# A change to a kernel

A Trainium2 kernel in Tile. Each change is traced through the code before it is run; then its result is given, and at the end why.

## The inputs

From the reference program:

~~~python
D_MODEL = 1024
BATCH = 1
SEQ = 1024
DEPTH = 1
RWKV_HEADS = 8
RWKV_HD = 64
RWKV_W = RWKV_HEADS * RWKV_HD
DECAY_LORA = 64
ICLR_LORA = 64
VRES_LORA = 32
GATE_LORA = 128
LNX_EPS = 64e-5
SB_HEADS = 8
SB_HD = 64
SB_W = SB_HEADS * SB_HD
SB_BLOCK = 128
MEM_LEN = 256
MEM_HEADS = 4
MEM_HD = 128
MEM_W = MEM_HEADS * MEM_HD
N_BRANCH = 3
BRANCH_W = 512
D_FF = 2816
CONV_W = 3
NORM_EPS = 1e-6
RWKV_SPLITS = (RWKV_W, RWKV_W, RWKV_W, DECAY_LORA, ICLR_LORA, GATE_LORA)
RWKV_COLS = sum(RWKV_SPLITS)
IN_COLS = RWKV_COLS + 3 * SB_W + MEM_W + N_BRANCH * D_MODEL
kernel_name = "hybrid_rwkv7_stickbreak_memxattn_convffn"
~~~

The reference program's inputs, by name, type and shape:

~~~text
x: float32 [1, 1024, 1024]
mem: float32 [1, 256, 1024]
norm1_g: float32 [1, 1024]
w_in: float32 [1, 1024, 6912]
shift_mu: float32 [1, 1792]
decay_w0: float32 [1, 512]
decay_w2: float32 [1, 64, 512]
iclr_a0: float32 [1, 512]
iclr_a2: float32 [1, 64, 512]
gate_g2: float32 [1, 128, 512]
k_k: float32 [1, 512]
k_a: float32 [1, 512]
r_k: float32 [1, 8, 64]
lnx_g: float32 [1, 512]
lnx_b: float32 [1, 512]
vres_v0: float32 [0, 512]
vres_v1: float32 [0, 512, 32]
vres_v2: float32 [0, 32, 512]
sb_q_norm_g: float32 [1, 64]
sb_k_norm_g: float32 [1, 64]
mem_norm_g: float32 [1, 1024]
w_mem_kv: float32 [1, 1024, 1024]
mem_q_norm_g: float32 [1, 128]
mem_k_norm_g: float32 [1, 128]
w_branch: float32 [1, 3, 512, 1024]
w_out: float32 [1, 1024, 1024]
norm2_g: float32 [1, 1024]
w_up: float32 [1, 1024, 5632]
conv_w: float32 [1, 3, 5632]
conv_b: float32 [1, 5632]
w_down: float32 [1, 2816, 1024]
~~~

## The kernel

This version passes the check below. Parts that the changes do not touch are left out, as marked.

~~~python
import functools
import itertools
import math
from contextlib import ExitStack
import numpy as np
import concourse.bass as bass
import concourse.tile as tile
from concourse import mybir
from concourse._compat import with_exitstack
F32 = mybir.dt.float32
F32R = mybir.dt.float32r
BF16 = mybir.dt.bfloat16
# ... lines 13 to 15 left out
T = 1024
# ... lines 17 to 19 left out
NG = NC // 2
# ... lines 21 to 26 left out
PCOLS = {}
# ... lines 28 to 38 left out
for _name, _w in (("ident", 128), ("blk", 128), ("ones", 128), ("mm", 128), ("ind", 2)):
# ... lines 40 to 42 left out
class Trunk:
    def __init__(self, ctx, tc, I, out):
        self.ctx, self.tc, self.nc, self.I, self.out = ctx, tc, tc.nc, I, out
# ... lines 46 to 49 left out
    def nm(self, s):
        self.uid += 1
        return f"{s}_{self.uid}"
    def t4(self, tag="w4", dt=F32, n=1024):
        pool = self.pool_a if tag in ("A", "it") else self.pool_w
        return pool.tile([128, n], dt, name=self.nm(tag), tag=tag, bufs=self.bufs_w[tag])
    def ps(self, tag="g"):
        return self.pool_ps.tile([128, 512], F32, name=self.nm(tag), tag=tag, bufs=self.bufs_p[tag])
    def small(self, tag, shape, dt=F32, bufs=2):
        return self.pool_s.tile(shape, dt, name=self.nm(tag), tag=tag, bufs=bufs)
    def par(self, name, i=0, n=1):
        o, _ = PCOLS[name]
        return self.params[:, o + i : o + i + n]
    def load_w(self, src, after=None):
# ... lines 64 to 87 left out
    def mm3(self, outs, w, x, first, last):
        for pi, (a, b) in enumerate(((0, 0), (0, 1), (1, 0))):
            for h, o in enumerate(outs):
                self.mmul(o, w[a], x[b][h], start=(first and pi == 0), stop=(last and pi == 2))
    def proj(self, src):
        w = self.split_w(src)
        out = [self.ps("mm"), self.ps("mm")]
# ... lines 95 to 98 left out
    def transpose(self, out, in_):
        n = in_.shape[0]
        self.pinned(self.nc.tensor.transpose(out, in_, self.ident[:n, :n]))
    def pinned(self, ins):
        if self.pin:
            self.tc.keep_in_program_order(ins)
            if self.strict:
                self.behind(ins, self.last_fixed.get(ins.ins.engine))
            self.last_fixed[ins.ins.engine] = ins
        return ins
# ... lines 109 to 113 left out
    def mmul(self, *a, **k):
        self.pinned(self.nc.tensor.matmul(*a, **k))
    def colsum(self, out, sq, ones, start=True, stop=True):
        for q in (0, 64):
            self.mmul(out[q : q + 64], sq[:, q : q + 64], ones, start=start, stop=stop)
    def setup(self):
        nc, tc = self.nc, self.tc
        E = self.ctx.enter_context
        self.pool_c = E(tc.tile_pool(name="const", bufs=1))
        self.bufs_p = {"mm": 4, "g": 4}
        self.pool_ps = E(tc.tile_pool(name="psum", bufs=4, space=bass.MemoryType.PSUM))
        self.pool_d = E(tc.tile_pool(name="dram", bufs=1, space=bass.MemoryType.DRAM))
        self.pool_wt = E(tc.tile_pool(name="weights", bufs=2))
# ... lines 127 to 133 left out
        self.ident, self.blk, self.ones = kon("ident"), kon("blk"), kon("ones")
        self.mm_mask, self.ind = kon("mm"), kon("ind")
# ... lines 136 to 138 left out
        self.td = self.pool_d.tile([2, NG, 2, 64, 2, 128], F32, name="td")
        self.yd = self.pool_d.tile([3, 4, 128, 1024], F32, name="yd")
# ... lines 141 to 147 left out
    def consts(self):
        nc = self.nc
        self.half = self.pool_c.tile([128, 16], F32, name="half")
        nc.vector.memset(self.half, -0.5)
# ... lines 152 to 158 left out
    def rsqrt(self, out, ss, n, scale, eps, fixed=False):
# ... lines 160 to 164 left out
        nc.gpsimd.tensor_tensor(out, t[:, :n], self.half[:, :n], ALU.pow)
    def startup(self):
# ... lines 167 to 171 left out
        pi = self.ps("g")
        for _ in range(13):
            self.mmul(pi, idle[:, :128], idle[:, :512], start=True, stop=True)
# ... lines 175 to 179 left out
        def load_x():
            k = len(xr)
            xr.append(load(nc.sync, self.t4("at"), self.I["xT"][k * 128 : (k + 1) * 128, :]))
# ... lines 183 to 250 left out
        pps = [[self.ps(t), self.ps(t)] for t in ("mm", "mm", "g")]
        opened = set()
        def product(k, i, parts=((0, 0), (0, 1), (1, 0))):
            ks = slice(k * 128, (k + 1) * 128)
            for a, b in parts:
                for h, o in enumerate(pps[i]):
                    self.mmul(o, ws[i][a][:, ks], self.xin(k)[b][h], start=i not in opened, stop=(k == 7 and (a, b) == (1, 0)))
# ... lines 258 to 274 left out
        return self.shifted(4, "at", pps[2])
    def row_norm(self, sq):
        nc = self.nc
        pst = self.ps("g")
# ... lines 279 to 288 left out
        self.rex = self.t4("at")
        for j in range(8):
            nc.scalar.activation(self.rex[:, j * 128 : (j + 1) * 128], self.ones, AF.Copy, scale=self.rsc[:, j : j + 1])
    def row_spread(self):
        for h, pt in enumerate(self.bcast_heads(self.rex)):
            self.nc.scalar.activation(self.rbc[:, h * 512 : (h + 1) * 512], pt, AF.Copy)
# ... lines 295 to 309 left out
    def finish_tails(self):
        while self.tails:
            self.tails.pop(0)()
# ... lines 313 to 322 left out
    def bcast_heads(self, ex):
        out = []
        for h in range(2):
            pt = self.ps("g")
            for j in range(4):
                self.transpose(pt[:, j * 128 : (j + 1) * 128], ex[:, (h * 4 + j) * 128 : (h * 4 + j + 1) * 128])
            out.append(pt)
        return out
    def head_ss(self, sq):
        nc = self.nc
        pst = self.ps("g")
# ... lines 334 to 343 left out
    def shift_item(self, ti, out, name):
        w = self.split_w(self.I["w_in"][ti])
        yield
        pp = [self.ps("mm"), self.ps("mm")]
# ... lines 348 to 355 left out
        out.append(self.shifted(ti, "at", pp))
# ... lines 357 to 361 left out
    def rwkv_prep(self, p, krv, need):
# ... lines 363 to 369 left out
        if p == 0:
            for _ in range(6):
# ... lines 372 to 375 left out
        for hs in halves:
            pa, pu = self.ps("g"), self.ps("g")
            self.mmul(pa, lora[64:128, cs], wa[64:128, hs], start=True, stop=True)
            self.mmul(pu, lora[0:64, cs], wa[0:64, hs], start=True, stop=True)
            act(a[:, hs], pa, AF.Sigmoid, bias=self.par("a0", p))
            act(su[:, hs], pu, AF.Sigmoid, bias=self.par("w0", p))
# ... lines 382 to 384 left out
        act(kp, a, AF.Identity, scale=self.par("k_a", p), bias=self.omka[:, p : p + 1])
        yield
        yield
        cc = Q = su
        self.pinned(nc.vector.tensor_tensor_scan(cc, self.seg, su, 0.0, ALU.mult, ALU.add))
# ... lines 390 to 396 left out
        nc.gpsimd.tensor_tensor(inv, mx, self.half[:, :16], ALU.pow)
        g = self.t4("qk")
        for hs in halves:
            pgh = self.ps("g")
            self.mmul(pgh, lora[:, 512 + p * 128 : 512 + (p + 1) * 128], self.sg[:, hs], start=True, stop=True)
            act(g[:, hs], pgh, AF.Copy)
        act(P, cc, AF.Exp, scale=-EXPM, bias=self.offs[:, 0:1])
        pc = self.pc[p]
        act(pc, cc.rearrange("p (c s) -> p c s", c=NC)[:, :, 63], AF.Exp, scale=-EXPM)
        act(Q, cc, AF.Exp, scale=EXPM, bias=self.offs[:, 1:2])
        for _ in range(3):
# ... lines 408 to 413 left out
        for h, hs in enumerate(halves):
            pt = self.ps("g")
            for j in range(4):
                self.transpose(pt[:, j * 128 : (j + 1) * 128], v[:, (h * 4 + j) * 128 : (h * 4 + j + 1) * 128])
            act(vt[:, hs], pt, AF.Copy)
# ... lines 419 to 430 left out
        for hs in halves:
            pbs.append(self.ps("g"))
            self.mmul(pbs[-1], self.blk, rk[:, hs], start=True, stop=True)
        for hs, bc in zip(halves, bcs):
# ... lines 435 to 437 left out
        def chain(h, out):
            hs = halves[h]
            bk, ra = self.t4("qk"), self.t4("qk")
            out.extend((bk, ra))
            bk4, ra4 = (x.rearrange("p (c u s) -> p c u s", c=8, u=2) for x in (bk, ra))
# ... lines 443 to 445 left out
            self.spill(p, h, 0, ra, nc.sync)
# ... lines 447 to 452 left out
        def gram(h, bk, ra):
            pms = []
            for f in range(2):
                pm = [self.ps("g"), self.ps("g")]
                for c in range(4):
                    o = (f * 4 + c) * 128
                    for h2 in range(2):
                        q = slice(h2 * 64, h2 * 64 + 64)
                        self.mmul(pm[h2][:, c * 128 : (c + 1) * 128], bk[q, o : o + 128], ra[q, o : o + 128], start=True, stop=True)
                pms.append(pm)
            for f, pm in enumerate(pms):
                mt = self.t4("at")
# ... lines 465 to 471 left out
                for h2 in range(2):
                    i0 = p * 32 + h2 * 16 + h * 8 + f * 4
                    nc.sync.dma_start(self.mad[i0 : i0 + 4].rearrange("c s t -> s c t"), mt4[64 - h2 * 64 : 128 - h2 * 64, :, h2, 64:128])
# ... lines 475 to 482 left out
        def turned(h, bp):
            bt = self.t4("at")
            for f in range(2):
                pt = self.ps("g")
                for c in range(4):
                    self.transpose(pt[:, c * 128 : (c + 1) * 128], bp[:, (f * 4 + c) * 128 : (f * 4 + c + 1) * 128])
                act(bt[:, f * 512 : (f + 1) * 512], pt, AF.Copy)
            self.spill(p, h, 256, bt, nc.scalar)
# ... lines 491 to 493 left out
        bp = decayed(0, u0[0])
        for hs, pb in zip(halves, pbs):
            tt(bon[:, hs], pb, v[:, hs], ALU.mult)
        yield
        stt(bon, bon, self.par("lnx_b", p), g, ALU.add, ALU.mult)
        act(g, g, AF.Copy, scale=self.par("lnx_g", p))
        nc.sync.dma_start(self.ggd[p, 1], bon)
        nc.scalar.dma_start(self.ggd[p, 0], g)
        yield
        yield from gram(0, *u0)
        rest = chain(1, u1)
        next(rest)
        yield
        turned(0, bp)
        next(rest)
        yield
        next(rest)
        yield
        bp = decayed(1, u1[0])
        yield
        yield
        yield from gram(1, *u1)
        yield
        turned(1, bp)
        nc.gpsimd.dma_start(self.inst[p * 32 : p * 32 + 32], self.mad[p * 32 : p * 32 + 32])
        yield
    def inverse(self):
        nc = self.nc
        X = self.inst
        for s in range(1, 63):
            n = 63 - s
            tmp = self.t4("it")
            tv = tmp[:, : s * n].rearrange("p (j t) -> p j t", j=s)
            self.pinned(nc.vector.tensor_tensor(tv, X[:, 0:s, s : s + 1].to_broadcast([128, s, n]), X[:, s : s + 1, s + 1 : 64].to_broadcast([128, s, n]), ALU.mult))
            yield
            self.pinned(nc.vector.tensor_tensor(X[:, 0:s, s + 1 : 64], X[:, 0:s, s + 1 : 64], tv, ALU.add))
            yield
        nc.vector.memset(X.rearrange("p s t -> p (s t)")[:, 0 : 64 * 64 : 65], 1.0)
        for p in range(4):
# ... lines 533 to 539 stand in the diff
        nc = self.nc
        self.y = [self.t4("qk") for _ in range(4)]
        uv, v1 = self.t4("ys", n=512), self.t4("v1", n=256)
        U = [uv[:, :256], uv[:, 256:]]
        nc.gpsimd.memset(U[0], 0.0)
        hq = [slice(0, 64), slice(64, 128)]
        heads = [(p, h2) for p in range(4) for h2 in range(2)]
        Ls, VTs, Vs = {}, {}, {}
        norm = iter(())
        def load(g, p, what="LV"):
            if "L" in what:
                last = (g * 4 + p) % 8 == 7
                Ls[g, p] = self.t4("it", n=1080)[:, :1024] if last else self.t4("at")
                nc.sync.dma_start(Ls[g, p], self.scr[p, g])
            if "V" in what and p % 2 == 0:
                V2 = Vs[g, p // 2] = self.t4("qk")
                for h2 in range(2):
                    nc.sync.dma_start(V2[hq[h2], h2 * 256 : h2 * 256 + 256], self.vd[p // 2, h2, g].rearrange("s c i -> s (c i)"))
                nc.sync.dma_start(V2[:, 512:768], self.td[p // 2, g].rearrange("h s p i -> (h s) (p i)"))
                for i in range(2):
                    VTs[g, p + i] = [V2[:, h2 * 256 + i * 128 : h2 * 256 + i * 128 + 128] for h2 in range(2)], V2[:, 512 + i * 128 : 640 + i * 128]
        for p in range(4):
            load(0, p, "L")
        yield
        for p in range(0, 4, 2):
            load(0, p, "V")
        yield
# ... lines 567 to 574 stand in the diff
            us = []
            for p in range(4):
                L, (V, TT) = Ls[g, p], VTs[g, p]
                us.append((
                    U[c % 2][:, col[p]], L[:, cc * 128 : (cc + 1) * 128], L[:, 256 + cc * 128 : 256 + (cc + 1) * 128],
                    L[:, 512 + cc * 256 : 512 + (cc + 1) * 256], [v[:, cc * 64 : (cc + 1) * 64] for v in V],
                    TT[:, cc * 64 : (cc + 1) * 64]))
            return us
# ... lines 583 to 605 stand in the diff
                    four(U[1 - c % 2]), four(U[c % 2]), self.pcs[:, :, c : c + 1].to_broadcast([128, 4, 64]), ALU.mult))
            yield
            next(norm, None)
# ... lines 609 to 626 stand in the diff
            if cc and g + 2 < NG:
                for p in range(4):
                    load(g + 2, p)
            for _ in range(2):
                next(norm, None)
            if c in (3, 7, 11, 13, 15):
                for _ in norm:
                    pass
                norm = self.norm_part(*{3: (0, 2), 7: (2, 4), 11: (4, 6), 13: (6, 7), 15: (7, 8)}[c])
                next(norm)
            if c == 13:
                self.gs = [self.load_gg(p) for p in range(2)]
            yield
        for _ in range(3):
            next(norm)
        self.norm = norm
    def norm_part(self, g0, g1):
        nc = self.nc
        nm, vs = self.small("hn", [128, 16]), self.small("hn", [128, 16])
        nh = 2 * (g1 - g0)
        ys = [y[:, g0 * 128 : g1 * 128] for y in self.y]
        for p, y in enumerate(ys):
            self.pinned(nc.vector.tensor_reduce(nm[:, p * nh : (p + 1) * nh], y.rearrange("p (g i) -> p g i", i=64), AX.X, ALU.add))
        self.pinned(nc.vector.tensor_scalar(nm[:, : 4 * nh], nm[:, : 4 * nh], -1.0 / 64, None, ALU.mult))
        yield
        groups = [(y[:, j * 64 : (j + 1) * 64], p * nh + j) for p, y in enumerate(ys) for j in range(nh)]
        for i in range(0, 4 * nh, 4):
            for y, j in groups[i : i + 4]:
                junk = self.small("jk", [128, 80], bufs=1)[:, :64]
                self.pinned(nc.scalar.activation(junk, y, AF.Square, bias=nm[:, j : j + 1], accum_out=vs[:, j : j + 1]))
            yield
        rs = self.small("hf", [128, 16], bufs=4)
        self.rsqrt(rs[:, : 4 * nh], vs[:, : 4 * nh], 4 * nh, 1.0 / 64, 64e-5, g0 == 7)
        yield
        for _ in range(0 if g0 == 7 else 3 if nh == 4 else 2):
            yield
        for i in range(2):
            for y, j in groups[i * 2 * nh : (i + 1) * 2 * nh]:
                self.pinned(nc.vector.tensor_scalar(y, y, nm[:, j : j + 1], rs[:, j : j + 1], ALU.add, ALU.mult))
            yield
    def group_norm(self):
        nc = self.nc
        gs = self.gs + [self.load_gg(2), self.load_gg(3, True)]
        hl = [(self.t4("qk", F32R), self.t4("A", F32R)) for _ in range(4)]
        self.yhl = hl
        def turn(p, h):
            hs, (gg, bg), y = slice(h * 512, (h + 1) * 512), gs[p], self.y[p]
            pt = self.ps("g")
            for j in range(4):
                self.transpose(pt[:, j * 128 : (j + 1) * 128], y[:, (h * 4 + j) * 128 : (h * 4 + j + 1) * 128])
            nc.vector.tensor_tensor(gg[:, hs], pt, gg[:, hs], ALU.mult)
# ... lines 678 to 691 left out
        for _ in range(4):
# ... lines 693 to 697 left out
    def load_gg(self, p, last=False):
        gg, bg = self.t4("at"), self.t4("it", n=1080)[:, :1024] if last else self.t4("at")
# ... lines 700 to 702 left out
    def sb_v(self):
# ... lines 704 to 706 left out
        def item(jg, kt):
            hi, lo = self.split_w(self.I["w_v"][kt])
            yield
            if kt == 0:
                out[jg] = [self.ps("mm") for _ in range(4)]
            def mm(kk, j):
# ... lines 713 to 715 left out
                for pi, (a, b) in enumerate(((self.xhi, hi), (self.xlo, hi), (self.xhi, lo))):
                    self.mmul(out[jg][j], a[k][:, js], b[:, w], start=(k == 0 and pi == 0), stop=(k == 7 and pi == 2))
            for i in range(4):
                for e in range(2):
                    if kt == 3:
                        mm(e, i)
                    else:
                        mm(i // 2, i % 2 * 2 + e)
                if kt == 3:
                    jj = jg * 4 + i
                    if i % 2 == 0:
                        raw = self.t4("at" if jg else "w4")
                    nc.scalar.activation(raw[:, (jj % 2) * 512 : (jj % 2 + 1) * 512], out[jg][i], AF.Copy, scale=self.rsc[:, jj : jj + 1])
                    if i % 2:
                        b = jj // 2 * 256 + 1
                        nc.scalar.dma_start(self.vsd[b : b + 256].rearrange("(e s) c -> s e c", e=2), raw.rearrange("s (e c) -> s e c", e=2))
                        self.raw.append(raw)
                if i == 2:
                    self.finish_tails()
                    self.settle()
                yield
        return [item(jg, kt) for jg in range(2) for kt in range(4)]
    def differ(self):
        nc = self.nc
        vl8 = self.t4("ys", n=512)
        self.smask = self.t4("at")
        nc.gpsimd.memset(self.smask[:, :896], 0.0)
        nc.sync.dma_start(self.smask[:, 896:], self.I["sb"])
        for i in range(4):
            v = self.t4("A")
            nc.sync.dma_start(v.rearrange("s (e c) -> s e c", e=2), self.vsd[i * 256 : i * 256 + 256].rearrange("(e s) c -> s e c", e=2))
            self.v.append(v)
        nc.sync.dma_start(vl8[0:8], self.vsd[128 : T + 1 : 128])
        self.vlast = vl8
    def difference(self, i):
        self.pinned(self.nc.vector.tensor_tensor(self.v[i], self.v[i], self.raw[i], ALU.subtract))
    def spread_last(self):
        nc, vl8 = self.nc, self.vlast
        self.vlast = self.small("jk", [128, 80], bufs=1)[:, :32]
# ... lines 755 to 761 stand in the diff
        n = 8 * nh
        t = self.small("hn", [128, 16])
        v3 = lambda x: x[:, :n].rearrange("p (j h) -> p j h", j=8)
        b3 = lambda x: x.unsqueeze(2).to_broadcast([128, 8, nh])
        nc.vector.tensor_tensor(v3(t), v3(pst), b3(self.rsc2), ALU.mult)
        f = self.small("hf", [128, 16], bufs=4)
        self.rsqrt(f[:, :n], t[:, :n], n, 1.0 / (width * fold * fold), 1e-6 / (fold * fold))
        if neg is not None:
            nc.gpsimd.tensor_tensor(v3(neg), v3(f), b3(self.rscn), ALU.mult)
            return neg
        nc.gpsimd.tensor_tensor(v3(f), v3(f), b3(self.rsc), ALU.mult)
        return f
    def proj_item(self, src, fin, hook={}):
        w = self.split_w(src)
        yield
        out = [self.ps("mm"), self.ps("mm")]
        for k in range(8):
            ks = slice(k * 128, (k + 1) * 128)
            self.mm3(out, [a[:, ks] for a in w], self.xin(k), k == 0, k == 7)
            if k == 4:
                self.close_gates()
            if k in hook:
                hook[k]()
            if k < 7 or self.strict:
                yield
        fin(out)
        if not self.strict:
            yield
    def close_gates(self):
        while self.open_gates:
            self.open_gates.pop(0)()
    def stream(self, items):
        gens = [i for i in items if not callable(i)]
        started = [0]
        def start(n):
            while started[0] <= min(n, len(gens) - 1):
                next(gens[started[0]])
                started[0] += 1
# ... lines 800 to 825 left out
        st = {}
# ... lines 827 to 870 left out
            st["f"] = self.head_norm(self.head_ss(st["q"][0]), 2, SBD, SBD ** -0.5, nf)
        w = self.I["w_in"]
        hooks = {1: lambda: k_split(1), 3: q_ss, 4: lambda: q_split(0), 6: lambda: q_split(1)}
        kq = {4: k_bc, 5: lambda: k_split(0)} if p else {5: k_bc, 6: lambda: k_split(0)}
        kh = {} if p else {k: functools.partial(self.difference, k - 3) for k in (3, 4, 5, 6)}
        return self.proj_item(w[18 + p], k_fin, kh), k_ss, self.proj_item(w[14 + p], q_fin, kq), hooks
    def sb_attn(self, qk, need):
        nc = self.nc
        units = [(p, half, h2, half * 4 + bb) for p in range(4) for h2 in range(2) for half in range(2) for bb in range(4)]
        st = {}
        def front(u):
            p, half, h2, b = units[u]
            need(f"sb{p}")
            S, K, KL, nf = qk[p]
            W = (b + 1) * 128
            ts = slice(b * 128, (b + 1) * 128)
            sn = self.t4("at", n=1024)
            for w0 in range(0, W, 512):
                w1 = min(w0 + 512, W)
                pz = self.ps("g")
                self.mmul(pz[:, : w1 - w0], S[h2][:, ts], K[h2][:, w0:w1], start=True, stop=False)
                self.mmul(pz[:, : w1 - w0], S[h2][:, ts], KL[h2][:, w0:w1], start=False, stop=True)
                i = 2 * b + h2
                self.pinned(nc.scalar.activation(sn[:, w0:w1], pz[:, : w1 - w0], AF.Sigmoid, scale=nf[:, i : i + 1]))
            st[u] = sn
        def weigh(u):
            W = (units[u][3] + 1) * 128
            sn = st[u]
            self.pinned(nc.vector.tensor_tensor_scan(sn[:, :W][:, ::-1], sn[:, :W][:, ::-1], self.smask[:, 1024 - W :][:, ::-1], 1.0, ALU.mult, ALU.max))
        def mid(u):
            b = units[u][3]
            W = (b + 1) * 128
            at, sn = self.t4("at"), st[u]
            st[u] = at
            for w0 in range(0, W, 512):
                w1 = min(w0 + 512, W)
                pt = self.ps("g")
                for o in range(w0, w1, 128):
# ... lines 909 to 941 stand in the diff
                    back(u - 6)
                if u < len(units):
                    front(u)
                yield
            elif u < len(units):
                front(u)
            if 2 <= u < len(units) + 2:
                mid(u - 2)
            if u < len(units):
                weigh(u)
            yield
            if u % 2:
                yield
    def mem_kv(self):
        nc = self.nc
        mhi, mlo, sqs, st = [], [], [], {}
        def load():
            i = len(sqs)
            st["raw"] = self.t4()
            nc.sync.dma_start(st["raw"], self.I["memT"][:, i * 1024 : (i + 1) * 1024])
        def prep():
            i = len(sqs)
            raw, sq = st.pop("raw"), self.t4()
            hi, lo = self.t4("qk", F32R), self.t4("qk", F32R)
            self.pinned(nc.scalar.activation(sq, raw, AF.Square))
            for kk in range(4):
                ks = slice(kk * 256, (kk + 1) * 256)
                g = self.par("memg", i * 4 + kk)
                self.pinned(nc.scalar.activation(hi[:, ks], raw[:, ks], AF.Copy, scale=g))
                nc.vector.scalar_tensor_tensor(lo[:, ks], raw[:, ks], g, hi[:, ks].bitcast(F32), ALU.mult, ALU.subtract)
            mhi.append(hi)
            mlo.append(lo)
            sqs.append(sq)
        def ss(j):
            if j == 0:
                st["ss"] = self.ps("g")
            pst = st["ss"]
            for k in range(8):
# ... lines 980 to 991 left out
        def mv(kt):
            whi, wlo = self.split_w(self.I["w_mv"][kt])
            yield
            if kt == 0:
                st["pv"] = [self.ps("mm"), self.ps("mm")]
            pv = st["pv"]
            for kk in range(2):
                k = kt * 2 + kk
                ws = slice(kk * 512, (kk + 1) * 512)
                for j in range(2):
                    js = slice(j * 128, (j + 1) * 128)
                    for pi, (a, w) in enumerate(((mhi, whi), (mlo, whi), (mhi, wlo))):
                        self.mmul(pv[j], mx(a, k, js), w[:, ws], start=(k == 0 and pi == 0), stop=(k == 7 and pi == 2))
# ... lines 1005 to 1012 left out
        def mk(h):
            w = self.split_w(self.I["w_mk"][h])
            yield
            if h == 0:
                st["k"] = self.t4("at"), self.t4("at")
            sq, kr = st["k"]
            hs = slice(h * 256, (h + 1) * 256)
            pk = self.ps("mm")[:, :256]
# ... lines 1021 to 1029 left out
        def behind(n, gen, f):
            for i, _ in enumerate(gen):
# ... lines 1032 to 1037 left out
    def mem_kss(self):
        nc = self.nc
        sq, kr, rm, rm2 = self.mk
        pst = self.ps("g")
# ... lines 1042 to 1055 left out
    def mem_kbc(self):
        nc = self.nc
        kr, ex = self.mk
        for i in range(2):
            hs = slice(i * 512, (i + 1) * 512)
            pt = self.ps("g")
            for j in range(4):
                self.transpose(pt[:, j * 128 : (j + 1) * 128], ex[:, (i * 4 + j) * 128 : (i * 4 + j + 1) * 128])
            nc.vector.tensor_tensor(kr[:, hs], kr[:, hs], pt, ALU.mult)
        self.vm = self.t4("at")
# ... lines 1066 to 1074 left out
    def mem_q(self, h, out, hook):
        nc = self.nc
        st = []
# ... lines 1078 to 1086 left out
        def ss():
            sq, qhi, qlo = st
            pst = self.ps("g")
# ... lines 1090 to 1093 left out
    def mem_attn(self, mq, need):
# ... lines 1095 to 1097 left out
        def front(v):
# ... lines 1099 to 1101 left out
            e = self.t4("at")
            sm = self.small("sm", [128, 4])
            for b2 in range(2):
                pz = self.ps("g")
# ... lines 1106 to 1110 left out
                self.pinned(nc.vector.tensor_reduce(mxt, pz.rearrange("p (u m) -> p u m", u=2), AX.X, ALU.max))
# ... lines 1112 to 1114 left out
                for u in range(2):
                    o = (b2 * 2 + u) * 256
                    self.pinned(nc.scalar.activation(
                        e[:, o : o + 256], pz[:, u * 256 : (u + 1) * 256], AF.Exp, bias=nb[:, u : u + 1],
# ... lines 1119 to 1124 left out
        def mid(v):
            e, pT, pL = es[v], self.t4("at", F32R), self.t4("at", F32R)
            for j in range(2):
                pt = self.ps("g")
                for b in range(4):
                    self.transpose(pt[:, b * 128 : (b + 1) * 128], e[:, b * 256 + j * 128 : b * 256 + (j + 1) * 128])
                js = slice(j * 512, (j + 1) * 512)
                self.pinned(nc.scalar.activation(pT[:, js], pt, AF.Copy))
                self.pinned(nc.vector.tensor_tensor(pL[:, js], pt, pT[:, js].bitcast(F32), ALU.subtract))
            es[v] = pT, pL
        def back(v):
            h, i = units[v]
            pT = es.pop(v)
            y = self.t4("ys", n=512)
            py = self.ps("mm")
            for j in range(2):
                o = j * 512 + h * 128
                self.mm3([py], [t[:, o : o + 128] for t in self.vm], [[t[:, j * 512 : (j + 1) * 512]] for t in pT], j == 0, j == 1)
            self.pinned(nc.scalar.activation(y, py, AF.Copy))
            nc.scalar.dma_start(self.yd[2, h, :, i * 512 : (i + 1) * 512], y)
# ... lines 1145 to 1153 left out
    def load_y(self, b, st):
        nc = self.nc
        ys, out = [], []
        st["y"] = out
        def first():
            for k in range(4):
                ys.append(self.t4("A", F32R))
                nc.sync.dma_start(ys[k].bitcast(F32), self.yd[b, k])
        def split(k):
            if k == 0:
                st["hi"] = self.pool_a.tile([128, 4, 1024], F32R, name=self.nm("yhi"), tag="inst")
            hi, y = st["hi"][:, k], ys[k]
# ... lines 1166 to 1172 left out
    def branch_item(self, b, d, st, first):
# ... lines 1174 to 1183 left out
        pp = [self.ps("mm"), self.ps("mm")]
# ... lines 1185 to 1189 left out
        g = st.pop(("g", d))
# ... lines 1191 to 1197 left out
        st = {}
# ... lines 1199 to 1205 left out
    def load_wo(self, k):
        slots = ["qk"] * 4 + ["at"] * 4 + ["it", "sp"] + ["qk"] * 4 + ["at"] * 2
        hl = [self.pool_l.tile([128, 1024], F32R, name="wo_sp", tag="sp", bufs=1) if s == "sp" else self.t4(s, F32R) for s in slots[2 * k : 2 * k + 2]]
        self.wo.append(self.split_raw(self.load_w(self.I["w_out"][k], self.last_go if k > 3 else None), *hl, k > 3))
    def branch_last(self):
# ... lines 1211 to 1215 left out
        self.mg0 = [[mg(f"mg0_{i}_{k}", [128, 2, 512]) for k in range(4)] for i in range(2)]
        self.mg1 = [[[mg(f"mg1_{i}_{t}_{k}", [128, 4, 256]) for k in range(2)] for t in range(2)] for i in range(2)]
        rest = []
        go = {}
        def load(d):
            if d < 8:
                go[d] = self.t4("at"), self.t4()
# ... lines 1223 to 1225 left out
        for d in range(8):
# ... lines 1227 to 1229 left out
            g, o = go.pop(d)
            pp = [self.ps("mm"), self.ps("mm")]
            if d == 0:
                for h in range(2):
                    for i, (a, b) in enumerate(((0, 0), (1, 0), (0, 1))):
                        for k in range(4):
                            self.mmul(pp[h], w[a][:, k * 256 : k * 256 + 128], y[k][b][:, h * 512 : (h + 1) * 512],
# ... lines 1237 to 1245 left out
            while rest:
                rest.pop(0)()
            for h in range(2):
# ... lines 1249 to 1254 left out
                for hi, lo, ts in parts:
                    nc.scalar.activation(hi, g[:, ts], AF.Copy)
                    rest.append(lambda lo=lo, x=g[:, ts], hi=hi: self.pinned(nc.vector.tensor_tensor(lo, x, hi.bitcast(F32), ALU.subtract)))
        while rest:
            rest.pop(0)()
        self.pin = False
    def out_proj(self):
# ... lines 1262 to 1266 left out
        raw1 = [self.t4("A").rearrange("p (k t) -> p k t", k=2) for _ in range(4)]
        def mm(tts, hooks={}):
            pp = [[self.ps("mm"), self.ps("mm")] for _ in tts]
            for k in range(8):
                for tt, o in zip(tts, pp):
# ... lines 1272 to 1299 left out
        def spread(tt, sq):
            tl = slice((tt % 4) * 128, (tt % 4 + 1) * 128)
            for kb in range(2):
                pt = self.ps("g")
                for kk in range(4):
                    k = kb * 4 + kk
                    self.transpose(pt[:, kk * 128 : (kk + 1) * 128], sq[:, k * 128 : (k + 1) * 128])
                for kk in range(4):
                    k = kb * 4 + kk
                    dst = raw0[:, k, tl] if tt < 4 else raw1[k // 2][:, k % 2, tl]
                    src = pt[:, kk * 128 : (kk + 1) * 128]
                    if kk < 2:
                        self.pinned(nc.scalar.activation(dst, src, AF.Copy, scale=self.par("g2", k)))
                    else:
                        self.pinned(nc.vector.tensor_scalar(dst, src, self.par("g2", k), None, ALU.mult))
        def halves(j):
            return [raw0[:, 2 * j : 2 * j + 2], raw0[:, 4 + 2 * j : 6 + 2 * j], raw1[j], raw1[2 + j]]
        def sums(t0, t1, parts=(0, 1)):
            ts = slice(t0, t1)
            tt = lambda *a: self.pinned(nc.vector.tensor_tensor(*a, ALU.subtract))
            for part in parts:
                for j in range(2):
                    b11, b21, b12, b22 = (x[:, :, ts] for x in halves(j))
                    if part == 0:
                        tt(b11, b12, b11)
                        tt(t2[j][:, :, ts], b22, b11)
                    else:
                        tt(b12, b22, b12)
                        tt(b21, t2[j][:, :, ts], b21)
        def high(name, src, ts=slice(0, 512), js=(0, 1)):
            for j in js:
                self.pinned(nc.scalar.activation(self.B[name][0][j][:, :, ts], src[j][:, :, ts], AF.Copy))
        def low(name, src, eng, ts=slice(0, 512), js=(0, 1)):
            for j in js:
                hi, lo = self.B[name][0][j][:, :, ts], self.B[name][1][j][:, :, ts]
                self.pinned(eng.tensor_tensor(lo, src[j][:, :, ts], hi.bitcast(F32), ALU.subtract))
        def operand(name, pool, tag, **kw):
            self.B[name] = [[pool.tile([128, 2, 512], F32R, name=f"B{name}_{i}_{j}", tag=tag, **kw) for j in range(2)] for i in range(2)]
        def late(tt):
            spread(tt, sqs.pop(tt))
# ... lines 1340 to 1353 left out
        t2 = [self.pool_wt.tile([128, 2, 512], F32, name=self.nm("t2"), tag="wr", bufs=2) for _ in range(2)]
# ... lines 1355 to 1371 left out
        first = mm((0, 1))
        w1 = weights(0, "at")
        for tt in range(2):
            sqs[tt] = norm(tt, first[tt])
        for tt in range(2, 8):
            self.pin = tt == 7
            pp = mm((tt,), {3: (0,), 6: (1,)} if tt == 2 else {4: (tt - 1,)})[0]
# ... lines 1379 to 1390 left out
    def up_phase(self, raws, t2, operand, high, low, late, sums):
# ... lines 1392 to 1400 left out
        def g_all(f):
            if f != 1:
                return [inst[:, j] for j in range(4)]
            if f not in g_of:
                ts = [self.pool_l.tile([128, 2, 512], F32, name=self.nm("ga"), tag="l4") for _ in range(2)]
                g_of[f] = [ts[j // 2][:, j % 2] for j in range(4)]
            return g_of[f]
        side = {1: "11", 2: "21", 3: "22", 4: "T4", 5: "T1", 6: "T2", 7: "T3"}
        pairs = [(o + 2 * f, f, o > 0) for f in range(NF // 2) for o in (0, NF)]
        W, st = {}, {}
        def load(n):
            if n < len(pairs):
                tag, m = ("rw", pairs[n][0]) if n % 2 else ("wr", pairs[n][0])
                pool = self.pool_r if n % 2 else self.pool_wt
                W[n] = [pool.tile([128, 1024], F32, name=self.nm(tag), tag=tag, bufs=2) for _ in range(2)]
# ... lines 1416 to 1453 left out
        def prep3(n):
# ... lines 1455 to 1458 left out
            if n:
                W.pop(n)
                del st[n, "s"]
                st[n, 3] = hl(st.pop((n, "s4")), self.pool_l, ("l4", "l4"), 512, n < 3, engine(n)[1])
        def product(n, i, bank, first, last):
            w, b = st.pop((n, i)), self.B[side[i]]
            for k in range(4):
                ks = slice(k * 128, (k + 1) * 128)
                for pi, (u, v) in enumerate(((0, 0), (0, 1), (1, 0))):
                    self.mmul(
                        bank, w[u][:, ks], b[v][k // 2][:, k % 2], start=(first and k == 0 and pi == 0),
                        stop=(k == 3 and pi == 2), skip_group_check=not first)
        def bank():
            return self.ps("mm")
# ... lines 1473 to 1480 left out
        def conv_half(n, i, u, sg, h):
            m = pairs[n][0] + i
            c = self.ps("g")
            keep = self.pinned if n == 0 else lambda ins: None
            keep(nc.scalar.activation(c, u[:, 2 + h * 512 : 514 + h * 512], AF.Identity, scale=self.par("cw2", m), bias=self.par("cb", m)))
# ... lines 1486 to 1494 left out
        def conv(n, i, u):
            sg = None if pairs[n][2] else self.pool_l.tile([128, 2, 512], F32, name=self.nm("sg"), tag="sp", bufs=1)
            hs = [conv_half(n, i, u, sg, h) for h in range(2)]
            for g in hs * 3 if n == 0 else [g for g in hs for _ in range(3)]:
# ... lines 1499 to 1518 left out
        def step(n, i):
# ... lines 1520 to 1526 left out
            elif i == 2:
                A = st.pop((n, "A"))
# ... lines 1529 to 1542 left out
            elif i == 7:
                Bk = st.pop((n, "B"))
                product(n, 7, Bk, False, True)
                if n == 0:
                    v = st[n, "u2"]
                    self.pinned(nc.vector.tensor_tensor(v[:, L2], Bk, st.pop((n, "p1")), ALU.add))
# ... lines 1549 to 1552 left out
                keep(nc.vector.tensor_tensor(v[:, L2], Bk, st.pop((n, "p1")), ALU.add))
# ... lines 1554 to 1557 left out
            elif i in (4, 41):
                if i == 4:
                    step(n, 40)
                Dk = st.pop((n, "D"))
                v = st[n, "u2"]
                nc.vector.tensor_tensor(v[:, L2], v[:, L2], Dk, ALU.subtract)
                if n == 0:
                    return st.pop((n, "u2"))
                if n + 1 < len(pairs):
                    conv(n, 1, st.pop((n, "u2")))
            elif i == 3:
                C = st.pop((n, "C"))
                product(n, 3, C, False, True)
                u = st.pop((n, "u1"))
# ... lines 1572 to 1574 left out
                if n + 1 == len(pairs):
                    conv(n, 1, st.pop((n, "u2")))
# ... lines 1577 to 1583 left out
        def u1_first(n):
            A = st.pop((n, "A"))
# ... lines 1586 to 1588 left out
        hi = lambda name, ts: high(name, src[name], ts)
        lo = lambda name, ts, eng=nc.vector: low(name, src[name], eng, ts)
# ... lines 1591 to 1621 left out
        st[0, 3] = hl(self.early[3][:, R], self.pool_l, ("l4", "l4"), 512, True, nc.vector)
# ... lines 1623 to 1667 left out
    def down_phase(self):
# ... lines 1669 to 1673 left out
        us = [self.pool_wt.tile([128, 2, 512], F32, name=self.nm("u23"), tag="wl", bufs=2) for _ in range(2)]
        U = [us[tt // 2][:, tt % 2] for tt in range(4)]
# ... lines 1676 to 1707 left out
        def residual(half, n, tt):
            return self.x2d[half * 4 + tt, :, n * 512 : (n + 1) * 512]
        def xtiles(half, n):
# ... lines 1711 to 1713 left out
            for tt in range(4):
                nc.sync.dma_start(x[tt], residual(half, n, tt))
            return x
        def put(half, n, tt, src, eng=nc.scalar, cols=slice(0, 512)):
            row = half * 4 + tt
            cs = slice(n * 512 + cols.start, n * 512 + cols.stop)
            self.pinned(eng.dma_start(self.out[0, row * 128 : (row + 1) * 128, cs], src))
        puts, sums = [], []
        add = lambda o, a, b, op=ALU.add: self.pinned(nc.vector.tensor_tensor(o, a, b, op))
        def complete(tt):
            for half, n, x, terms in sums:
                for y in terms:
                    add(x[tt], x[tt], y[tt])
                puts.append((half, n, tt, x[tt]))
# ... lines 1728 to 1733 left out
        def drain(i, banks):
# ... lines 1735 to 1738 left out
            for tt, p in enumerate(banks):
# ... lines 1740 to 1765 left out
        banks = {"mm": [], "g": []}
        for s, (i, f) in enumerate(steps):
            tag = "mm" if i in (1, 6, 7, 2) else "g"
            if f == 0 and i not in (5, 7):
                banks[tag] = [self.ps(tag) for _ in range(4)]
            A, Wt = ready.pop(s)
            for tt in range(4):
                tl = slice(tt * 128, (tt + 1) * 128)
                for pi, (u, v) in enumerate(((0, 0), (0, 1), (1, 0))):
                    self.mmul(banks[tag][tt], A[:, u, tl], Wt[:, v], start=(f == 0 and pi == 0 and i not in (5, 7)),
                              stop=(f == NP - 1 and pi == 2), skip_group_check=i in (5, 7))
# ... lines 1777 to 1784 left out
            if s in (2, 4):
                self.last_sums.pop(0)()
# ... lines 1787 to 1789 left out
            if f == NP - 1:
                drain(i, banks[tag])
# ... lines 1792 to 1805 left out
    def run(self):
# ... lines 1807 to 1810 left out
        self.pool_a = sr.enter_context(tc.tile_pool(name="ap", bufs=1, side="right"))
        self.bufs_w = {"w4": 3, "A": 4, "qk": 9, "at": 9, "ys": 1, "v1": 1, "it": 1}
# ... lines 1813 to 1816 left out
        drain = lambda g: [None for _ in g]
        chain = itertools.chain
        self.pool_w = sw.enter_context(tc.tile_pool(name="w1", bufs=1, side="right"))
        krv, qk, mq = ([[] for _ in range(4)] for _ in range(3))
# ... lines 1821 to 1827 left out
        zero = self.t4("ys", n=512)
# ... lines 1829 to 1834 left out
        gate = lambda hook={}: self.gate_item(*gq.pop(0), hook)
# ... lines 1836 to 1851 left out
        def pumped():
            due = 0
            for _ in self.stream(items):
# ... lines 1855 to 1888 left out
        self.pool_l = sl.enter_context(tc.tile_pool(name="l4", bufs=16))
        self.branch_last()
        sums = self.out_proj()
        sw.close()
        self.bufs_r = {"u": 3, "p1": 2}
        self.pool_r = sr.enter_context(tc.tile_pool(name="ff", bufs=2, side="right", reuse_waits="tile"))
# ... lines 1895 to 1898 left out
def layout(inputs):
    f = lambda a: np.ascontiguousarray(np.asarray(a))
    g = {k: np.asarray(v) for k, v in inputs.items()}
    col = lambda a, n: a.reshape(n, 128).T
    w_in = g["w_in"][0]
    cw = g["conv_w"][0]
    par = np.concatenate([
        col(g["norm1_g"][0], 8), col(g["shift_mu"][0], 14), col(g["decay_w0"][0], 4), col(g["iclr_a0"][0], 4),
        col(g["k_k"][0], 4), col(g["k_a"][0], 4), col(g["r_k"][0].reshape(-1), 4), col(g["lnx_g"][0], 4), col(g["lnx_b"][0], 4),
        np.tile(g["sb_q_norm_g"][0], 2)[:, None], np.tile(g["sb_k_norm_g"][0], 2)[:, None], col(g["mem_norm_g"][0], 8),
        g["mem_q_norm_g"][0][:, None], g["mem_k_norm_g"][0][:, None], col(g["norm2_g"][0], 8),
        col(cw[0], 44), col(cw[1], 44), col(cw[2], 44), col(g["conv_b"][0], 44)], axis=1)
# ... lines 1911 to 1915 left out
    put("ident", np.eye(128))
# ... lines 1917 to 1919 left out
    mm = np.where(i[None, :] < 64, s <= t, s < t)
    put("mm", mm)
    put("ind", (i[:, None] // 64 == np.arange(2)[None, :]))
    tiles = lambda w, n: w.reshape(8, 128, n, 128).transpose(2, 1, 0, 3).reshape(n, 128, 1024)
    rows = lambda w: w.reshape(4, 2, 128, 512).transpose(0, 2, 1, 3).reshape(4, 128, 1024)
    wkv = g["w_mem_kv"][0]
    return {
# ... lines 1927 to 1934 left out
        "w_v": f(rows(w_in[:, 2816:3328])),
        "lora": f(np.concatenate([np.concatenate([g["decay_w2"][0], g["iclr_a2"][0]], axis=0), g["gate_g2"][0]], axis=1)),
        "w_mk": f(tiles(wkv[:, :512], 4)),
        "w_mv": f(rows(wkv[:, 512:])),
# ... lines 1939 to 1944 left out
    I = {k: nc.dram_tensor(f"in_{k}_dram", a.shape, mybir.dt.from_np(a.dtype), kind="ExternalInput").ap() for k, a in arrays.items()}
# ... lines 1946 to 1956 left out
~~~

## The check

Each version is built for the chip and then run in the instruction-level simulator with its race detector on. The run must end, and the outputs must be finite and agree with the reference within bounds. A version can fail by a data race, a semaphore race, a deadlock, NaN or inf, wrong values, a read of memory that it has not written, or a refusal by the build. The simulator fills memory that was never written with NaN and refuses most reads of bytes that still belong to an earlier tile. Tile gives a tile its slot at its first write; tiles of one tag take their slots in the order in which the code first writes them, while other ready work may be reordered; a deadlock over slots is found when the kernel is built. The race detector takes semaphore waits and drains, with what follows from them, as order. Queue order serves between TensorE's matmuls and transposes, except in the row-tile case below; on another engine it does not order a compute instruction's write after an earlier compute instruction's read, whatever the distance. It also counts as data races, when nothing orders them, two engines on one PSUM bank and 32-partition quadrant, reads included; two matmuls from different row tiles of one tiling mode into one bank and quadrant; and two Pool instructions in which different Q7 cores both read or both write the same 16 partitions, the cores being counted from each operand's start partition. A wait on an engine's compute instruction covers its earlier compute instructions. Most reads of SBUF or PSUM bytes last written under another tensor's name are refused, padding included.

## Change 1, to the kernel above

~~~diff
--- before.py
+++ after.py
@@ -533,7 +533,7 @@
             for h2 in range(2):
                 for cc in range(2):
                     i0 = p * 32 + h2 * 16 + cc
-                    nc.gpsimd.dma_start(self.td[p // 2, :, h2, :, p % 2, cc * 64 : cc * 64 + 64], X[i0 : i0 + 15 : 2])
+                    nc.gpsimd.dma_start(self.td[p // 2, :, h2 ^ p // 2, :, p % 2, cc * 64 : cc * 64 + 64], X[i0 : i0 + 15 : 2])
                     for _ in range(3):
                         yield
     def stage2(self):
@@ -567,8 +567,13 @@
         for p in range(4):
             load(1, p)
         yield
-        bA, bW, bY, bS = (self.ps("g") for _ in range(4))
+        banks, bY = [self.ps("g") for _ in range(2)], [self.ps("g") for _ in range(2)]
         col = [slice(p * 64, p * 64 + 64) for p in range(4)]
+        acol = [slice(p % 2 * 64, p % 2 * 64 + 64) for p in range(4)]
+        wcol = [slice(128 + p % 2 * 64, 192 + p % 2 * 64) for p in range(4)]
+        scol = [slice(256 + p * 64, 320 + p * 64) for p in range(4)]
+        heads = [(p, h2) for p in (0, 2, 1, 3) for h2 in range(2)]
+        side = lambda p, h2: hq[h2 ^ p // 2]
         two = lambda x: x.rearrange("p (i c) -> p i c", i=2)
         def chunk(c):
             g, cc = c // 2, c % 2
@@ -583,23 +588,26 @@
         def head(c, us):
             for p, h2 in heads:
                 _, _, _, M, wv, _ = us[p]
-                self.mmul(bA[hq[h2], col[p]], M[hq[h2], h2 * 128 + 64 : h2 * 128 + 128], wv[h2][hq[h2]], start=(p == 0), stop=True, skip_group_check=(p > 0))
+                self.mmul(banks[p // 2][side(p, h2), acol[p]], M[hq[h2], h2 * 128 + 64 : h2 * 128 + 128], wv[h2][hq[h2]],
+                          start=(p % 2 == 0), stop=True, skip_group_check=(p % 2 > 0))
             for p, h2 in heads if c else ():
                 Up, ra = us[p][:2]
-                self.mmul(bA[hq[h2], col[p]], ra[hq[h2], 64:128], Up[hq[h2]], start=False, stop=True, skip_group_check=True)
-            self.pinned(nc.vector.tensor_copy(v1, bA[:, :256]))
+                self.mmul(banks[p // 2][side(p, h2), acol[p]], ra[hq[h2], 64:128], Up[hq[h2]], start=False, stop=True, skip_group_check=True)
+            for i, b in enumerate(banks):
+                self.pinned(nc.vector.tensor_copy(v1[:, i * 128 : i * 128 + 128], b[:, :128]))
         us = chunk(0)
         head(0, us)
         yield
         for c in range(NC):
             g, cc = c // 2, c % 2
             for p, h2 in heads:
-                self.mmul(bW[hq[1 - h2], col[p]], us[p][5][hq[h2]], v1[hq[h2], col[p]], start=True, stop=True)
+                q = side(p, h2)
+                self.mmul(banks[p // 2][hq[1 - h2], wcol[p]], us[p][5][q], v1[q, col[p]], start=True, stop=True)
             for i in range(2):
                 for h2 in range(2):
                     q = hq[1 - h2]
                     dst = Vs[g, i][q, h2 * 256 : h2 * 256 + 256].rearrange("p (i c) -> p i c", i=2)[:, :, cc * 64 : cc * 64 + 64]
-                    self.pinned(nc.scalar.activation(dst, two(bW[q, i * 128 : i * 128 + 128]), AF.Copy))
+                    self.pinned(nc.scalar.activation(dst, two(banks[i][q, 128:256]), AF.Copy))
             if c < NC - 1:
                 four = lambda x: x.rearrange("p (i c) -> p i c", i=4)
                 self.pinned(nc.vector.tensor_tensor(
@@ -609,18 +617,19 @@
             if c < NC - 1:
                 for p, (_, _, bt, _, wv, _) in enumerate(us):
                     for h2, q in enumerate(hq):
-                        self.mmul(bS[q, col[p]], bt[:, q], wv[h2], start=True, stop=True)
+                        self.mmul(banks[0][q, scol[p]], bt[:, q], wv[h2], start=True, stop=True)
                 un = U[1 - c % 2]
-                self.pinned(nc.vector.tensor_tensor(un, un, bS[:, :256], ALU.add))
+                self.pinned(nc.vector.tensor_tensor(un, un, banks[0][:, 256:512], ALU.add))
             for p, (_, _, _, M, wv, _) in enumerate(us):
-                for h2, q in enumerate(hq):
-                    self.mmul(bY[q, col[p]], M[:, h2 * 128 : h2 * 128 + 64], wv[h2], start=(p == 0), stop=True, skip_group_check=(p > 0))
+                for h2 in range(2):
+                    self.mmul(bY[p // 2][side(p, h2), acol[p]], M[:, h2 * 128 : h2 * 128 + 64], wv[h2],
+                              start=(p % 2 == 0), stop=True, skip_group_check=(p % 2 > 0))
             for p, h2 in heads if c else ():
                 Up, ra = us[p][:2]
-                self.mmul(bY[hq[h2], col[p]], ra[hq[h2], 0:64], Up[hq[h2]], start=False, stop=True, skip_group_check=True)
+                self.mmul(bY[p // 2][side(p, h2), acol[p]], ra[hq[h2], 0:64], Up[hq[h2]], start=False, stop=True, skip_group_check=True)
             for p, h2 in heads:
                 self.pinned(nc.scalar.activation(
-                    self.y[p][cc * 64 : cc * 64 + 64, g * 128 + h2 * 64 : g * 128 + h2 * 64 + 64], bY[hq[h2], col[p]], AF.Copy))
+                    self.y[p][cc * 64 : cc * 64 + 64, g * 128 + h2 * 64 : g * 128 + h2 * 64 + 64], bY[p // 2][side(p, h2), acol[p]], AF.Copy))
             if c < NC - 1:
                 us = chunk(c + 1)
                 head(c + 1, us)
@@ -755,7 +764,9 @@
         pt = self.ps("g")
         for u in range(8):
             for e in range(2):
-                self.mmul(pt[e * 64 : e * 64 + 64, u * 4 : u * 4 + 4], vl8[0:8, u * 64 : u * 64 + 64], self.ident[0:8, e:8:2], start=True, stop=True)
+                pick = self.ident[0:8, 0:8].rearrange("p (a b) -> p a b", a=2)[:, :, slice(1, 3) if e else slice(0, 4, 3)]
+                o = pt[e * 64 : e * 64 + 64, u * 4 : u * 4 + 4].rearrange("p (a b) -> p a b", a=2)
+                self.mmul(o, vl8[0:8, u * 64 : u * 64 + 64], pick, start=True, stop=True)
         nc.vector.tensor_copy(self.vlast, pt[:, :32])
     def head_norm(self, pst, nh, width, fold, neg=None):
         nc = self.nc
@@ -909,33 +920,28 @@
                     self.transpose(pt[:, o - w0 : o - w0 + 128], sn[:, o : o + 128])
                 self.pinned(nc.scalar.activation(at[:, w0:w1], pt[:, : w1 - w0], AF.Copy))
         def back(u):
-            for v in (u, u + 2):
-                values(v)
-        def values(u):
             p, half, h2, b = units[u]
-            ats = [st.pop(u + i) for i in range(2)]
-            if b % 4 == 0:
-                st["py"] = self.ps("mm")
-            py = st["py"]
-            ts = slice(b % 4 * 64, b % 4 * 64 + 128)
-            for j in range(b + 2):
-                vo = (j % 2) * 512 + p * 128 + h2 * 64
-                for i, at in enumerate(ats):
-                    if j <= b + i:
-                        self.mmul(
-                            py[i * 64 : i * 64 + 64, ts], self.v[j // 2][:, vo : vo + 64], at[:, j * 128 : (j + 1) * 128],
-                            start=(j == 0), stop=(j == b + i))
-            if b % 4 == 2:
-                q = slice(h2 * 64, h2 * 64 + 64)
-                y = self.t4("ys", n=512)
-                for i in range(2):
-                    rows = slice(i * 64, i * 64 + 64)
-                    for bb in range(2):
-                        o, bi = (2 * bb + i) * 128, (2 * p + h2) * 4 + half * 2 + bb
-                        nc.scalar.activation(
-                            y[q, o : o + 128], py[rows, bb * 128 : bb * 128 + 128], AF.Identity,
-                            bias=self.vlast[rows, bi : bi + 1])
-                nc.scalar.dma_start(self.yd[1, p, q, half * 512 : (half + 1) * 512], y[q])
+            ats = [st.pop(u + i) for i in range(4)]
+            py = self.ps("mm")
+            sides = ((0, 3), (1, 2))
+            runs = [[(w, j) for w in side for j in range(b + w + 1)] for side in sides]
+            for pair in zip(*runs):
+                for i, (w, j) in enumerate(pair):
+                    vo = (j % 2) * 512 + p * 128 + h2 * 64
+                    ts = slice(w // 2 * 128, w // 2 * 128 + 128)
+                    self.mmul(
+                        py[i * 64 : i * 64 + 64, ts], self.v[j // 2][:, vo : vo + 64], ats[w][:, j * 128 : (j + 1) * 128],
+                        start=(j == 0), stop=(j == b + w))
+            q = slice(h2 * 64, h2 * 64 + 64)
+            y = self.t4("ys", n=512)
+            for i, side in enumerate(sides):
+                rows = slice(i * 64, i * 64 + 64)
+                for w in side:
+                    bi = (2 * p + h2) * 4 + half * 2 + w // 2
+                    nc.scalar.activation(
+                        y[q, w * 128 : w * 128 + 128], py[rows, w // 2 * 128 : w // 2 * 128 + 128], AF.Identity,
+                        bias=self.vlast[rows, bi : bi + 1])
+            nc.scalar.dma_start(self.yd[1, p, q, half * 512 : (half + 1) * 512], y[q])
         for u in range(len(units) + 4):
             if u % 2 == 0:
                 if u >= 6 and u % 4 == 2:
~~~

### Trace

1. Hunks, in order.
 - `inverse`: the half index of the DRAM tile `td` becomes `h2 ^ p // 2`.
 - `stage2` setup: four "g" PSUM tiles, now `banks[0..1]` and `bY[0..1]`. New column maps are `acol` (0:128), `wcol` (128:256) and `scol` (256:512). `heads` is reordered to p = 0, 2, 1, 3, and `side` is new.
 - `head` and W: A and W share `banks[p // 2]`. `v1` is filled by two copies.
 - S goes to `banks[0]` columns 256:512. Y is split over two banks by `p // 2`.
 - `spread_last`: the rhs picks other identity columns, and the output is 3-D.
 - `back`: `values` is folded in. Four blocks go to two column halves, (0,3) and (1,2).

2. `td` layout. `//` binds tighter than `^`, so the index is `h2 ^ (p // 2)`. For p=0,1 it is h2; for p=2,3 it is 1-h2. Both values of h occur for each p, so every byte of `[2, NG, 2, 64, 2, 128]` is still written. The reader is `self.td[p // 2, g].rearrange("h s p i -> (h s) (p i)")`, which puts h on partitions 64h. For p=2, h2=0 the block therefore sits on 64:128, and `side(2,0)=hq[0^1]` is also 64:128. This matches.

3. Does `v1` hold the head that W expects? `head` writes `banks[p // 2][side(p,h2), acol[p]]`. The copies put bank i, columns 0:128, into `v1[:, i*128:i*128+128]`. For p=3 that is bank 1, columns 64:128, then v1 192:256, which is `col[3]`. W reads `us[p][5][q]` and `v1[q, col[p]]` with the same q, so both operands start on the same partition and belong to one head. The output is `hq[1-h2]`, the rows from which the ACT copy takes `q = hq[1 - h2]`, columns 128:256, for bank i. `wcol` gives 128:192 and 192:256, so all 128 columns read have been written. The place in `Vs` is unchanged, so `wv` still feeds S and Y as before.

4. Accumulation bits in `banks`. The head order is (0,0),(0,1),(2,0),(2,1),(1,*),(3,*). Start is set for p=0 and p=2, once in each half of each bank. In bank 1, (2,0) clears partitions 64:128 and (2,1) clears 0:64. p=1 and p=3 follow without start on columns 64:128, find clear bits and overwrite. Per the Trainium skill's PSUM page, a `first_mm` clears the bits of the whole bank in the written quadrants and leaves the data. The `ra` matmuls for c ≥ 1 then add on set bits. No start lands between them: W comes only after `v1`, and S after W's copies. W's later start (p=1 after p=0) clears bits, but W and S are single-shot products, so nothing is lost. This holds for c=0 (no `ra`) and c=15 (no S, no next head).

5. Is there a row-tile conflict in one bank and quadrant, now that A and W share a bank? In bank 0, `head` uses row half h2 into column half h2; W uses row half h2 into column half 1-h2. So partitions 0:64 get row tile 0 from A and row tile 64 from W. In bank 1 A has row h2 into 1-h2, and W has row 1-h2 into 1-h2, so they differ there too. Queue order would not serve for these pairs.
 - A to W: W's rhs is `v1`. Its bank-i columns come from the DVE copy of that bank, which reads both halves after every A matmul of the bank. The semaphore chain PE, DVE, PE orders the pair.
 - W(c) to A(c+1): the ACT copies read W and write `Vs`. Y(c), and S when present, read all 128 rows of `wv`, so PE has waited for those copies before `head(c + 1)` in the queue. That orders this pair too.
 - Inside A, or inside W, each quadrant of each bank sees a single row tile. The suspicion closes.

6. Two engines in one shared bank. Bank 0 is read by ACT (W), written by PE (S), and read by DVE (A copy and `un`). S(0,0) writes partitions 0:64 and directly needs, of ACT's two copies out of bank 0, the one that writes `wv[0]`; the copy for h2=1 reads bank 0 on 0:64. Could they overlap? These are accesses to one PSUM tile, and same-bank pairs of two engines within a tensor are serialized by the framework, so S waits. Likewise `un = un + banks[0][:, 256:512]` ends before `head(c + 1)` writes bank 0; the `ra` products need that new U anyway. The DVE A copy precedes W and the ACT read follows it, so DVE and ACT do not meet. `scol` spans 256:512, exactly one read region. DVE takes one PSUM input there, which is legal.

7. Y banks. The loop runs p=0,1,2,3 with K=128. p=0 starts both halves of `bY[0]`, and p=2 both halves of `bY[1]` by `side`. p=1 and p=3 overwrite clear bits. The `ra` products go to the same `side` and `acol`; in `bY[1]` row half h2 always goes to column half 1-h2, so each quadrant has one 64-row tile. ACT reads back `bY[p // 2][side(p, h2), acol[p]]` into y at h2's columns. The head meaning is kept.

8. Cycle check. The orders are:
 - PE: head, W, S, Y, next head.
 - DVE: two copies, decay, `un`, two copies.
 - ACT: W copies, Y copies.

 Each wait points backward in these orders. The "g" tag still takes four tiles out of four. No cycle appears.

9. `spread_last`. `ident[0:8,0:8]` as (a b) with a=2, b=4: for e=0 `slice(0,4,3)` gives b=0,3, so columns 0,3,4,7; for e=1 `slice(1,3)` gives 1,2,5,6. An uneven stop such as 4 by 3 has the same form as `X[i0 : i0 + 15 : 2]`, giving two elements. rhs is [8,2,2] and the output [64,2,2], so four columns each; partitions come from dim 0 and later dims are free steps. Both halves write columns 0:32, all that `pt[:, :32]` copies. The order in a group of four is half*2 + place in side.

10. `back`. Calls come at u%4==2 with u-6, so 0, 4, 8, ...; `b` is 0 or 4 there. `st.pop(u + i)` takes four tiles; at u=6 the last, 3, was made by `mid(3)` at u=5. Run lengths are (b+1)+(b+4) and (b+2)+(b+3), both 2b+5: 5 for b=0 and 13 for b=4. `zip` therefore drops nothing. For b=4, w=3, j ends at 7: `self.v[3]`, `at` columns 896:1024, written since W=(7+1)*128.

11. Groups in `back`. Side 0 runs w=0 to its stop, then w=3 with start; the clear touches only bits in quadrants 0 and 1, while w=0's finished data stay. Side 1, on quadrants 2 and 3, is independent. Column ranges are w//2*128: w=0 and w=1 at 0:128, w=3 and w=2 at 128:256. All K is 128, so there are no row tiles.

12. Evacuation. y columns w*128 for w=0,3,1,2 cover 0:512 before the DMA of `y[q]`. The bias index half*2 + w//2 gives: side 0 w=0→0, w=3→1; side 1 w=1→0, w=2→1. Step 9's columns for half=1 are 4,7 and 5,6, the blocks b+w. They match. ACT reads wait for the whole tile's matmuls, and the next `py` is a new "mm" tile.

13. Weighing. Indices, bits and coverage agree in every hunk. The riskiest new access is W writing the bank quadrants that A wrote from the other row tile; `us[p][5][q], v1[q, col[p]]` closes it, since `v1` is the copy of that very bank. What remains is small: builder checks on the 3-D matmul operands, and group state that the printed lines do not show. The forecast is a pass.

Verdict before the run: it passes the check (chance of passing: 88 in 100).

### Result

The version passed the check. It also gave the right result on a Trainium2 chip.

## Why change 1 passed

A near version failed with a data race:

~~~text
PsumBankConflict: PSUM bank conflict (core 0): PE WRITE(g_1276_7091) and the earlier PE WRITE(g_1276_7091) both use PSUM bank 0, partitions 64-95, and nothing orders them: the earlier instruction is PE instruction #4093 and engine PE is only synchronized with PE instructions through #4061. PSUM collision: two Tensor Engine matmuls from different row tiles (stationary operands at SBUF partitions 64 and 0, tiling mode 64x64) write the same PSUM bank quadrant (partitions 64-127 and 64-127) without ordering. The PE array runs different row tiles of one tiling mode concurrently; on trn2 this is NRT error 1004 (PSUM_COLLISION) at 4 or more fp32 columns per matmul and silently wrong sums at 1-2 col [cut]
~~~

From that version to this one (the hunks that bear on the fault; one other is left out):

~~~diff
--- before.py
+++ after.py
@@ -568,6 +568,11 @@
             load(1, p)
         yield
-        bA, bW, bY, bS = (self.ps("g") for _ in range(4))
+        banks, bY = [self.ps("g") for _ in range(2)], [self.ps("g") for _ in range(2)]
         col = [slice(p * 64, p * 64 + 64) for p in range(4)]
+        acol = [slice(p % 2 * 64, p % 2 * 64 + 64) for p in range(4)]
+        wcol = [slice(128 + p % 2 * 64, 192 + p % 2 * 64) for p in range(4)]
+        scol = [slice(256 + p * 64, 320 + p * 64) for p in range(4)]
+        heads = [(p, h2) for p in (0, 2, 1, 3) for h2 in range(2)]
+        side = lambda p, h2: hq[h2 ^ p // 2]
         two = lambda x: x.rearrange("p (i c) -> p i c", i=2)
         def chunk(c):
@@ -584,9 +589,11 @@
             for p, h2 in heads:
                 _, _, _, M, wv, _ = us[p]
-                self.mmul(bA[hq[h2 ^ p % 2], col[p]], M[hq[h2], h2 * 128 + 64 : h2 * 128 + 128], wv[h2][hq[h2]], start=(p == 0), stop=True, skip_group_check=(p > 0))
+                self.mmul(banks[p // 2][side(p, h2), acol[p]], M[hq[h2], h2 * 128 + 64 : h2 * 128 + 128], wv[h2][hq[h2]],
+                          start=(p % 2 == 0), stop=True, skip_group_check=(p % 2 > 0))
             for p, h2 in heads if c else ():
                 Up, ra = us[p][:2]
-                self.mmul(bA[hq[h2 ^ p % 2], col[p]], ra[hq[h2], 64:128], Up[hq[h2]], start=False, stop=True, skip_group_check=True)
-            self.pinned(nc.vector.tensor_copy(v1, bA[:, :256]))
+                self.mmul(banks[p // 2][side(p, h2), acol[p]], ra[hq[h2], 64:128], Up[hq[h2]], start=False, stop=True, skip_group_check=True)
+            for i, b in enumerate(banks):
+                self.pinned(nc.vector.tensor_copy(v1[:, i * 128 : i * 128 + 128], b[:, :128]))
         us = chunk(0)
         head(0, us)
@@ -595,11 +602,11 @@
             g, cc = c // 2, c % 2
             for p, h2 in heads:
-                q = hq[h2 ^ p % 2]
-                self.mmul(bW[hq[1 - h2], col[p]], us[p][5][q], v1[q, col[p]], start=True, stop=True)
+                q = side(p, h2)
+                self.mmul(banks[p // 2][hq[1 - h2], wcol[p]], us[p][5][q], v1[q, col[p]], start=True, stop=True)
             for i in range(2):
                 for h2 in range(2):
                     q = hq[1 - h2]
                     dst = Vs[g, i][q, h2 * 256 : h2 * 256 + 256].rearrange("p (i c) -> p i c", i=2)[:, :, cc * 64 : cc * 64 + 64]
-                    self.pinned(nc.scalar.activation(dst, two(bW[q, i * 128 : i * 128 + 128]), AF.Copy))
+                    self.pinned(nc.scalar.activation(dst, two(banks[i][q, 128:256]), AF.Copy))
             if c < NC - 1:
                 four = lambda x: x.rearrange("p (i c) -> p i c", i=4)
@@ -611,16 +618,17 @@
                 for p, (_, _, bt, _, wv, _) in enumerate(us):
                     for h2, q in enumerate(hq):
-                        self.mmul(bS[q, col[p]], bt[:, q], wv[h2], start=True, stop=True)
+                        self.mmul(banks[0][q, scol[p]], bt[:, q], wv[h2], start=True, stop=True)
                 un = U[1 - c % 2]
-                self.pinned(nc.vector.tensor_tensor(un, un, bS[:, :256], ALU.add))
+                self.pinned(nc.vector.tensor_tensor(un, un, banks[0][:, 256:512], ALU.add))
             for p, (_, _, _, M, wv, _) in enumerate(us):
                 for h2 in range(2):
-                    self.mmul(bY[hq[h2 ^ p % 2], col[p]], M[:, h2 * 128 : h2 * 128 + 64], wv[h2], start=(p == 0), stop=True, skip_group_check=(p > 0))
+                    self.mmul(bY[p // 2][side(p, h2), acol[p]], M[:, h2 * 128 : h2 * 128 + 64], wv[h2],
+                              start=(p % 2 == 0), stop=True, skip_group_check=(p % 2 > 0))
             for p, h2 in heads if c else ():
                 Up, ra = us[p][:2]
-                self.mmul(bY[hq[h2 ^ p % 2], col[p]], ra[hq[h2], 0:64], Up[hq[h2]], start=False, stop=True, skip_group_check=True)
+                self.mmul(bY[p // 2][side(p, h2), acol[p]], ra[hq[h2], 0:64], Up[hq[h2]], start=False, stop=True, skip_group_check=True)
             for p, h2 in heads:
                 self.pinned(nc.scalar.activation(
-                    self.y[p][cc * 64 : cc * 64 + 64, g * 128 + h2 * 64 : g * 128 + h2 * 64 + 64], bY[hq[h2 ^ p % 2], col[p]], AF.Copy))
+                    self.y[p][cc * 64 : cc * 64 + 64, g * 128 + h2 * 64 : g * 128 + h2 * 64 + 64], bY[p // 2][side(p, h2), acol[p]], AF.Copy))
             if c < NC - 1:
                 us = chunk(c + 1)
~~~

The riskiest place is the A products in `head`: 64-row operands `M[hq[h2], ...]` aimed at PSUM halves. In the near version the output was `bA[hq[h2 ^ p % 2], col[p]]`, one bank for all four p. Partitions 64:128 then took row tile 64 from (p=0, h2=1) and row tile 0 from (p=1, h2=0), with nothing between them. The message names that shape: stationary operands at partitions 64 and 0, both writing partitions 64-127 of one bank. It does not name the source lines; `head`'s A products are likely, since they run first; in that version W's products into bW and the `ra` products into bY also bring both row tiles into one bank half.

Here `side = lambda p, h2: hq[h2 ^ p // 2]` flips by pair, and `banks[p // 2]` and `bY[p // 2]` give each pair its own bank. Within A, within W, and within the `ra` products of Y, each bank half gets one row tile. W does bring the other row tile into A's quadrants, but it reads `v1`, copied from that bank after A. The next head follows Y, which needs `wv`, written by the ACT copies of W.

The deciding rule, that different row tiles of one tiling mode may not write one bank and quadrant unordered, stands in the message and in the Trainium skill's PSUM page.

The trace in hindsight. Steps 5 and 7 decided it: one row tile per bank half inside A and inside Y's `ra` products, and a semaphore chain through `v1` and `wv` between A and W.

Step 5's phrase "W has row 1-h2 into 1-h2" in bank 1 holds, since `side(p, h2)` is `hq[1 - h2]` for p=2,3. 

Step 6 leaned on the framework serializing same-bank pairs of two engines; the pass settles that for the simulator, and the chip run gave the right result. Step 13's doubt about builder checks on the 3-D operands is settled too.

To carry over. When 64-row matmuls are redirected to other PSUM halves, list for every bank and quadrant which operand start partitions write it, and where two of one tiling mode differ, find the semaphore wait or explicit drain between them.
